# A change to a kernel

A Trainium2 kernel in Tile. Each change is traced through the code before it is run; then its result is given, and at the end why.

## The inputs

From the reference program:

~~~python
D_MODEL = 2048
BATCH = 1
SEQ = 256
DEPTH = 1
HEAD_DIM = 128
MIX_WIDTH = D_MODEL
FOURIER_WIDTH = MIX_WIDTH // 4
ATTN_WIDTH = MIX_WIDTH - FOURIER_WIDTH
N_Q_HEADS = ATTN_WIDTH // HEAD_DIM
GQA_GROUP = 3
N_KV_HEADS = N_Q_HEADS // GQA_GROUP
KV_WIDTH = N_KV_HEADS * HEAD_DIM
FOURIER_GROUP_DIM = 128
N_FOURIER_GROUPS = FOURIER_WIDTH // FOURIER_GROUP_DIM
IN_WIDTH = ATTN_WIDTH + 2 * KV_WIDTH + FOURIER_WIDTH
WINDOW = 128
BLOCK = 128
D_FF = ((8 * D_MODEL // 3 + 127) // 128) * 128
CONV_WIDTH = 3
EPS = 1e-6
NEG_INF = -1e30
kernel_name = "hybrid_window_gqa_fnet_convffn_block"
_drawn_inputs = setup_inputs
def setup_inputs(seed: int = 0) -> dict:
    key = jax.random.key(seed)
    ks = jax.random.split(key, 16)
    f32 = jnp.float32
    x = jax.random.normal(ks[0], (BATCH, SEQ, D_MODEL), f32)
    norm1_g = 1.0 + 0.02 * jax.random.normal(ks[1], (D_MODEL,), f32)
    w_in = jax.random.normal(ks[2], (D_MODEL, IN_WIDTH), f32) * D_MODEL ** -0.5
    sink = 0.5 * jax.random.normal(ks[3], (N_Q_HEADS,), f32)
    w_fourier = jax.random.normal(ks[4], (N_FOURIER_GROUPS, FOURIER_GROUP_DIM, FOURIER_GROUP_DIM), f32) * FOURIER_GROUP_DIM ** -0.5
    attn_out_g = 1.0 + 0.02 * jax.random.normal(ks[5], (ATTN_WIDTH,), f32)
    fourier_out_g = 1.0 + 0.02 * jax.random.normal(ks[6], (FOURIER_WIDTH,), f32)
    w_out = jax.random.normal(ks[7], (MIX_WIDTH, D_MODEL), f32) * MIX_WIDTH ** -0.5
    norm2_g = 1.0 + 0.02 * jax.random.normal(ks[8], (D_MODEL,), f32)
    w_up = jax.random.normal(ks[9], (D_MODEL, 2 * D_FF), f32) * D_MODEL ** -0.5
    dw_w = jax.random.normal(ks[10], (CONV_WIDTH, 1, D_FF), f32) * CONV_WIDTH ** -0.5
    dw_b = 0.02 * jax.random.normal(ks[11], (D_FF,), f32)
    w_down = jax.random.normal(ks[12], (D_FF, D_MODEL), f32) * D_FF ** -0.5
    normf_g = 1.0 + 0.02 * jax.random.normal(ks[13], (D_MODEL,), f32)
    return {"x": x, "norm1_g": norm1_g, "w_in": w_in, "sink": sink, "w_fourier": w_fourier,
            "attn_out_g": attn_out_g, "fourier_out_g": fourier_out_g, "w_out": w_out,
            "norm2_g": norm2_g, "w_up": w_up, "dw_w": dw_w, "dw_b": dw_b, "w_down": w_down,
            "normf_g": normf_g}
def setup_inputs(seed=0):
    import zlib
    import numpy as np
    out = dict(_drawn_inputs(seed))
    spreads = {}
    factors = {'attn_out_g': 4.24,
     'fourier_out_g': 7.13,
     'norm2_g': 4.707,
     'dw_b': 6.794,
     'normf_g': 2.775}
    for name, (base, spread) in spreads.items():
        noise = np.random.default_rng([zlib.crc32(name.encode()), seed]).standard_normal(out[name].shape)
        drawn = base * np.exp(spread * noise) if base else spread * noise
        out[name] = __import__('jax').numpy.asarray(drawn.astype(out[name].dtype))
    for name, factor in factors.items():
        out[name] = (out[name] * factor).astype(out[name].dtype)
    return out
~~~

## The kernel

This version passes the check below. Parts that the changes do not touch are left out, as marked.

~~~python
from contextlib import ExitStack
import concourse.bass as bass
import concourse.tile as tile
from concourse import mybir
from concourse._compat import with_exitstack
from concourse.masks import make_identity
F32 = mybir.dt.float32
F32R = mybir.dt.float32r
AF = mybir.ActivationFunctionType
ALU = mybir.AluOpType
P = 128
D = 2048
S = 256
NK = D // P
HD = 128
NH = 12
NKV = 4
GQA = 3
NG = 4
AW = NH * HD
FW = NG * P
DFF = 5504
NF = DFF // P
EPS = 1e-6
WINDOW = 128
FAR = 1e32
WARM = 10
V_G1, V_G2, V_GA, V_GF, V_DW, V_DB, V_SINK = 0, 16, 32, 44, 48, 177, 220
V_N = 232
def slopes():
    def pow2(n):
        start = 2.0 ** (-8.0 / n)
        return [start ** (i + 1) for i in range(n)]
    return pow2(8) + pow2(16)[0::2][: NH - 8]
QK_ORDER = []
for _g in range(NKV):
    QK_ORDER += [("k", _g)] + [("q", _g * GQA + _i) for _i in range(GQA)]
OPENING = {("q", 1): 4, ("q", 7): 4, ("q", 10): 4}
OPENING.update({("k", g): 4 for g in range(NKV)})
N_U, N_V, N_QK = 0, 4, 8
N_OUT = N_QK + len(QK_ORDER)
OUT_ORDER = [(0, 0), (1, 0), (0, 1), (1, 1), (0, 3), (0, 2), (1, 3), (1, 2)]
OUT_ORDER += [(c, k) for c in (2, 3) for k in range(4)]
GROUPS = [list(range(4))] + [list(range(k, k + 8)) for k in range(4, 36, 8)]
LATE = list(range(36, 40))
LAST = list(range(40, NF))
SETS = [(0, 2)] + [(g, c) for g in range(1, len(GROUPS)) for c in range(2)]
FIRST_SET, LAST_SET = {0: SETS[0], 1: SETS[0]}, {0: SETS[-2], 1: SETS[-1]}
PRODUCTS = {
# ... lines 50 to 53 left out
PATTERNS = ["uuu" + "su" + "suu" * 6] + ["uuu" + "su" * 13 + "s"] * 3
PATTERNS += ["uuu" + "su" * 11 + "lslslsl"]
def ff_items():
    def ups(tiles):
        return [(kind, j) for j in tiles for kind in ("gate", "val")]
    def products(g):
        return [("product", *s, p) for s in SETS if s[0] == g for p in PRODUCTS[s[1]]]
    items = ups(GROUPS[0])
    for g, pattern in enumerate(PATTERNS):
        end = g == len(GROUPS) - 1
        todo = {
            "u": ups(LATE + LAST if end else GROUPS[g + 1]),
            "s": products(g),
            "l": [("down", 0, c) for c in range(4)] if end else [],
        }
        items += [todo[c].pop(0) for c in pattern]
        assert not any(todo.values())
    return items + [("last", c) for c in range(4)]
@with_exitstack
# ... lines 73 to 81 left out
    w_up: bass.AP,
    w_down: bass.AP,
    w_down_late: bass.AP,
    w_down_last: bass.AP,
    normf_g: bass.AP,
    c_pos: bass.AP,
    c_chan: bass.AP,
    c_rel: bass.AP,
    out: bass.AP,
):
    nc = tc.nc
    SL = slopes()
    ctx.enter_context(tc.manual_schedule())
    base = ctx.enter_context(tc.tile_pool(name="base", bufs=1))
    wp = ctx.enter_context(tc.tile_pool(name="wp", bufs=1))
    dram = ctx.enter_context(tc.tile_pool(name="dram", bufs=1, space=bass.MemoryType.DRAM))
    mm = ctx.enter_context(tc.tile_pool(name="mm", bufs=4, space=bass.MemoryType.PSUM))
    dn = ctx.enter_context(tc.tile_pool(name="dn", bufs=4, space=bass.MemoryType.PSUM))
    def f32(ap):
        return ap.bitcast(F32)
    def in_turn(ap):
        return ap.rearrange("p (a e) -> p e a", a=2)
    def by_parity(ap):
        return ap.rearrange("p (e a) -> p a e", a=2)
    def from_halves(t, q):
        return t.rearrange("p (a q e) -> p q e a", a=2, q=2)[:, q]
    def bank(pool, name):
        return pool.tile([P, 512], F32, tag=pool.name, name=name)
    units = [(None, 2048, "first")] * N_V
    units += [(w_in[i - N_V], 2048, "first" if i < N_QK else "still") for i in range(N_V, 24)]
    units += [(w_out[i], 2048, "moving") for i in range(16)]
    n_front = len(units)
    items, up_index = ff_items(), {}
    FIRST_PRODUCT = min(n for n, it in enumerate(items) if it[0] == "product")
    for n, it in enumerate(items):
        if it[0] == "product":
            continue
        up_index[n] = len(units)
        if it[0] in ("gate", "val"):
            form = "still" if n < FIRST_PRODUCT else "thirds"
            units.append((w_up[2 * it[1] + (it[0] == "val")], 2048, form))
        elif it[0] == "down":
            units.append((w_down_late[4 * it[1] + it[2]], 2048, "product"))
        else:
            units.append((w_down_last[it[1]], 512 * len(LAST), "product"))
    RAW = 3
    raws, halves = {}, {}
    PLACES = {"still": (0, 16), "thirds": (0, 32), "first": (16, 16), "moving": (0, 0), "product": (28, 28)}
    def parts_tile(name, place):
        t = wp.tile([P, 2 * 2048 + 128], F32R, tag="parts", name=name, bufs=3)
        oh, ol = PLACES[place]
        return t[:, oh : oh + 2048], t[:, 2048 + ol : 4096 + ol]
    def load(i):
        if i < len(units) - 1 and i not in raws:
            src, n, _ = units[i]
            raws[i] = wp.tile([P, 2048], F32, tag="raw", name=f"raw{i}", bufs=RAW)
            nc.sync.dma_start(raws[i][:, 0:n], src)
    def split(i):
        if i >= len(units):
            return
        _, n, place = units[i]
        raw = raws[i][:, 0:n]
        hi, lo = (t[:, 0:n] for t in parts_tile(f"parts{i}", place))
        nc.scalar.activation(hi, raw, AF.Copy)
        nc.vector.tensor_tensor(lo, raw, f32(hi), ALU.subtract)
        halves[i] = hi, lo
        load(i + RAW)
        load_more(i + RAW)
    KS = S + 512
    front = ctx.enter_context(ExitStack())
    fr = front.enter_context(tc.tile_pool(name="front", bufs=1))
    u_raw = fr.tile([P, NK + NK * KS], F32, tag="u_raw", name="u_raw")
    g1 = u_raw[:, 0:NK]
    def load_u(k, n):
        s = slice(NK + k * KS if k else 0, NK + (k + n) * KS)
        nc.sync.dma_start(u_raw[:, s], u_in[:, s])
    U_LOADS = [1] * 6 + [2] * 5
    for n, size in enumerate(U_LOADS):
        load_u(sum(U_LOADS[:n]), size)
    vec = base.tile([P, V_N], F32, tag="vec", name="vec")
    xs = [base.tile([P, 2, 512], F32, tag=f"xs{c}", name=f"xs{c}") for c in range(4)]
    for i in range(RAW):
        load(N_V + i)
        for c in (0, 1) if i == 0 else (2, 3) if i == 1 else ():
            nc.sync.dma_start(xs[c], x[:, :, c * 512 : (c + 1) * 512])
    warm = base.tile([P, 2], F32, tag="warm", name="warm")
    nc.vector.memset(warm, 0.0)
    nc.scalar.activation(warm[:, 0:1], warm[:, 1:2], AF.Copy)
    ones = base.tile([P, P], F32, tag="ones", name="ones")
    nc.gpsimd.memset(ones, 1.0)
    half_pow = base.tile([P, 2], F32, tag="half_pow", name="half_pow")
    nc.gpsimd.memset(half_pow, -0.5)
    ident = base.tile([P, P], F32, tag="ident", name="ident")
    make_identity(nc, ident)
    ps = bank(dn, "ps_warm")
    for _ in range(WARM):
        nc.tensor.matmul(ps[:, 0:P], ones, ones, start=True, stop=True)
    def split_scaled(dst, src, g):
        hi, lo = dst
        nc.scalar.activation(hi, src, AF.Copy, scale=g)
        nc.vector.scalar_tensor_tensor(lo, src, g, f32(hi), ALU.mult, ALU.subtract)
    def hi_lo(t):
        return (t[:, q * S : (q + 1) * S].rearrange("p (a e) -> p a e", a=2) for q in range(2))
    def lo_by_half(t):
        t = t.rearrange("p (a q e) -> p q a e", a=2, q=2)
        return t[:, 0], t[:, 1]
    hT = []
    for c in range(4):
        t = base.tile([P, 4, 512], F32R, tag=f"hT{c}", name=f"hT{c}")
        hT.append(t)
    def hk(k):
        return hT[k // 4][:, k % 4, :]
    def block(t, part, b, halves):
        o = b * S + part * P if halves else part * S + b * P
        return t[:, o : o + P]
    ps_u = [bank(mm, f"ps_u{b}") for b in range(2)]
    def u_weights(k, n):
        if k % 4 == 0:
            halves[k // 4] = parts_tile(f"parts{k // 4}", "first")
        q = k % 4
        hi, lo = (t[:, 512 * q : 512 * (q + n)] for t in halves[k // 4])
        hi, lo = (t.rearrange("p (k f) -> p k f", f=512) for t in (hi, lo))
        raw = u_raw[:, NK + k * KS : NK + (k + n) * KS]
        raw = raw.rearrange("p (k f) -> p k f", f=KS)[:, :, S:KS]
# ... lines 206 to 211 left out
    def u_tokens(k):
        o = NK + k * KS
        raw = u_raw[:, o : o + S].rearrange("p (a e) -> p a e", a=2)
        split_scaled(lo_by_half(hk(k)), raw, g1[:, k : k + 1])
    def u_products(k):
        hi, lo = (t[:, k % 4 * 512 : (k % 4 + 1) * 512] for t in halves[k // 4])
        for n, (part, w) in enumerate([(0, hi), (1, hi), (0, lo)]):
            for b in range(2):
                nc.tensor.matmul(
                    ps_u[b], block(hk(k), part, b, True), in_turn(w),
                    start=k == 0 and n == 0, stop=k == NK - 1 and n == 2,
                )
    k = 0
    for size in U_LOADS:
        if k:
            u_tokens(k)
# ... lines 228 to 237 left out
    cat_pool = pa.enter_context(tc.tile_pool(name="cat", bufs=16))
    ph = pa.enter_context(tc.tile_pool(name="pa", bufs=1))
    chan = cat_pool.tile([P, 512], F32, tag="cat", name="chan")[:, 0 : 2 * P]
    wfs = cat_pool.tile([P, FW], F32, tag="cat", name="wfs")
    pos = cat_pool.tile([P, 512], F32, tag="cat", name="pos")
    Gs = [cat_pool.tile([P, FW], F32, tag="cat", name=f"G{c}") for c in range(2)]
    pos_hi = cat_pool.tile([P, 512], F32R, tag="cat", name="pos_hi")
    pos_lo = cat_pool.tile([P, 512], F32R, tag="cat", name="pos_lo")
    rel = cat_pool.tile([P, 512], F32, tag="cat", name="rel")
    chan_hl, wfs_hi, wfs_lo = (
        cat_pool.tile([P, 512], F32R, tag="cat", name=n) for n in ("chan_hl", "wfs_hi", "wfs_lo")
# ... lines 249 to 252 left out
    def load_more(i):
        if i == N_V + RAW:
            nc.sync.dma_start(vec[:, NK:V_N], vecs[:, NK:V_N])
            nc.sync.dma_start(rel, c_rel)
    def vcol(o, n=1):
        return vec[:, o : o + n]
    def rstd_of(ssq, width, name, n=2, r=None):
        var = base.tile([P, n], F32, tag="var" + name, name="var" + name)
        nc.vector.tensor_scalar(var, ssq, 1.0 / width, EPS, ALU.mult, ALU.add)
        if r is None:
            r = base.tile([P, n], F32, tag="rstd" + name, name="rstd" + name)
        nc.gpsimd.tensor_tensor(r, var, half_pow[:, 0:n], ALU.pow)
        return r
    def row_ssq(parts, t, c, b, name):
        junk = wp.tile([P, 512], F32, tag="junk", name=f"junk{name}{c}{b}")
        nc.scalar.activation(
            junk, t[:, b, :], AF.Square, accum_out=parts[:, b, c : c + 1]
        )
    def spread_diagonals(r, name):
        dgs = []
        for b in range(2):
            dg = base.tile([P, P], F32, tag=f"diag{b}", name=f"diag{name}{b}")
            nc.vector.tensor_scalar(dg, ident, r[:, b : b + 1], None, ALU.mult)
            dgs.append(dg)
        return dgs
    def spread_sums(dgs, name):
        ps = bank(dn, "ps_spread" + name)
        for b in range(2):
            nc.tensor.matmul(
                ps[:, b * P : (b + 1) * P], ones, dgs[b], start=True, stop=True
            )
        return ps
    def spread(r, dst, name):
        ps = spread_sums(spread_diagonals(r, name), name)[:, :S]
        nc.vector.tensor_copy(by_parity(dst), ps.rearrange("p (a e) -> p a e", a=2))
    def moving_weights(hi, lo, n, kk, act, b, ps, first, last, q0=0, halves=False):
        for q, k in enumerate(kk, q0):
            ah, al = (block(act(k), part, b, halves) for part in range(2))
            wh, wl = (in_turn(w[:, q * n : (q + 1) * n]) for w in (hi, lo))
            nc.tensor.matmul(ps, ah, wh, start=first and q == q0, stop=False)
            nc.tensor.matmul(ps, al, wh, start=False, stop=False)
            nc.tensor.matmul(
                ps, ah, wl, start=False, stop=last and q == q0 + len(kk) - 1
            )
    def still_weights(hi, lo, ps, kk, lag=0):
        todo = [("hi", k) for k in kk[: lag + 1]]
        for n, k in enumerate(kk):
            todo.append(("lo", k))
            todo += [("hi", q) for q in kk[lag + 1 + n : lag + 2 + n]]
        for part, k in todo:
            h = hT[k // 4][:, k % 4, :]
            s = slice(k * P, (k + 1) * P)
            if part == "hi":
                nc.tensor.matmul(ps, hi[:, s], in_turn(h), start=k == 0, stop=False)
            else:
                nc.tensor.matmul(
                    ps[:, 0:S], lo[:, s], in_turn(h)[:, 0:P], start=False, stop=k == NK - 1
                )
    def still_thirds(hi, lo, ps):
        for k in range(NK):
            h = hT[k // 4][:, k % 4, :]
            s = slice(k * P, (k + 1) * P)
            for n, (w, part) in enumerate([(hi, 0), (hi, 1), (lo, 0)]):
                nc.tensor.matmul(
                    ps[:, 0:S], w[:, s], in_turn(h)[:, part * P : (part + 1) * P],
                    start=k == 0 and n == 0, stop=k == NK - 1 and n == 2,
                )
    later = []
    def step(i, ahead=2):
        todo, later[:] = list(later), []
        for g in todo:
            next(g, None)
        split(i + ahead)
        for g in todo:
            for _ in g:
                pass
    before, beside, behind = {}, {}, {}
    def at(when, i, f, *a):
        when.setdefault(i, []).append((f, a))
    def run(when, i):
        for f, a in when.pop(i, []):
            f(*a)
    def unit(i, work):
        run(before, i)
        work(*halves.pop(i))
        run(beside, i)
        step(i)
        run(behind, i)
    split(4)
    split(5)
    ssq1 = base.tile([P, 2, 4], F32, tag="ssq1", name="ssq1")
    r1 = base.tile([P, 2], F32, tag="rstd1", name="rstd1")
    rq_neg = ph.tile([P, 2], F32, tag="rq_neg", name="rq_neg")
    rq_pos = ph.tile([P, 2], F32, tag="rq_pos", name="rq_pos")
    rq_inv = ph.tile([P, 2], F32, tag="rq_inv", name="rq_inv")
    sink_neg = ph.tile([P, NH], F32, tag="sink_neg", name="sink_neg")
    def token_sums(c):
        for b in range(2):
            row_ssq(ssq1, xs[c], c, b, "a")
    def token_scales():
        tot1 = base.tile([P, 2], F32, tag="tot1", name="tot1")
        nc.vector.tensor_reduce(tot1, ssq1, mybir.AxisListType.X, ALU.add)
        rstd_of(tot1, D, "1", r=r1)
    def query_scales():
        nc.vector.tensor_scalar(rq_neg, r1, -(HD**-0.5), None, ALU.mult)
        nc.vector.tensor_scalar(rq_pos, r1, HD**-0.5, None, ALU.mult)
        nc.vector.reciprocal(rq_inv, rq_pos)
    def rows_out(hi, lo, ps):
        for b in range(2):
            r = r1[:, b : b + 1]
            nc.scalar.activation(hi[:, b, :], ps[b], AF.Copy, scale=r)
            nc.vector.scalar_tensor_tensor(
                lo[:, b, :], ps[b], r, f32(hi[:, b, :]), ALU.mult, ALU.subtract
            )
    def row_parts(name):
        return [
            ph.tile([P, 2, FW], F32R, tag=f"{name}_{p}", name=f"{name}_{p}")
            for p in ("hi", "lo")
        ]
    u_hi, u_lo = row_parts("u")
    v_hi, v_lo = row_parts("v")
    r1b = ph.tile([P, S], F32, tag="r1b", name="r1b")
    for c in range(4):
        at(beside if c < 2 else behind, 4, token_sums, c)
    at(behind, 4, token_scales)
    at(beside, 5, rows_out, u_hi, u_lo, ps_u)
    at(behind, 5, query_scales)
    def key_scales():
        row = dram.tile([1, S], F32, tag="row", name="row1")
        nc.gpsimd.dma_start(row[0].rearrange("(p b) -> p b", p=P), r1)
        nc.gpsimd.dma_start(r1b, row[0].partition_broadcast(P))
    at(behind, 5, key_scales)
    cat = {}
    def feature_out(ps, slot, g, sq, first):
        t = cat_pool.tile([P, 512], F32R, tag="cat", name=f"cat{slot}")
        split_scaled(hi_lo(t), ps, g)
        cat[slot] = t
        one = sq if first else ph.tile([P, S], F32, tag="sq1", name=f"sq{slot}", bufs=1)
        nc.scalar.activation(one.rearrange("p (a e) -> p a e", a=2), ps, AF.Square)
        if not first:
            nc.gpsimd.tensor_tensor(sq, sq, one, ALU.add)
    sums, r_af = {}, {}
    def total(sq, part):
        ps = bank(dn, "ps_tot" + part)
        for b in range(2):
            nc.tensor.matmul(
                ps[:, b : b + 1], sq[:, b * P : (b + 1) * P], ones[:, 0:1],
                start=True, stop=True,
            )
        sums[part] = ps
    def total_scale(part, width):
        r_af[part] = rstd_of(sums.pop(part)[:, 0:2], width, part)
    held = {}
    def fourier_parts():
        for t, lo in ((chan_hl[:, 0 : 2 * P], chan_hl[:, 2 * P :]), (wfs_hi, wfs_lo)):
            src = chan if lo is not wfs_lo else wfs
            nc.scalar.activation(t, src, AF.Copy)
            nc.vector.tensor_tensor(lo, src, f32(t), ALU.subtract)
    def fourier_positions():
        nc.scalar.activation(pos_hi, pos, AF.Copy)
        nc.vector.tensor_tensor(pos_lo, pos, f32(pos_hi), ALU.subtract)
    def fourier_weights():
        for part in range(2):
            ps = held["g", part] = bank(dn, f"ps_g{part}")
            for n, (o, w) in enumerate([(0, wfs_hi), (2 * P, wfs_hi), (0, wfs_lo)]):
                a = chan_hl[:, o + part * P : o + (part + 1) * P]
                nc.tensor.matmul(ps, a, in_turn(w), start=n == 0, stop=n == 2)
    def fourier_weights_out():
        for part in range(2):
            nc.scalar.activation(Gs[part], held.pop(("g", part)), AF.Copy)
    H = S // 2
    us = []
    def fourier_rows():
        for g in range(NG):
            ps = held["f", g] = bank(dn, f"ps_f{g}")
            for b in range(2):
                for n, (u, w) in enumerate(
                    [(u_hi, pos_hi), (u_hi, pos_lo), (u_lo, pos_hi)]
                ):
                    nc.tensor.matmul(
                        ps[:, 0:S], u[:, b, g * P : (g + 1) * P], from_halves(w, b),
                        start=b == 0 and n == 0, stop=b == 1 and n == 2,
                    )
    def fourier_rows_out():
        for g in range(NG):
            t = ph.tile([P, 512], F32, tag="sc", name=f"uf{g}", bufs=4)[:, 0:S]
            if g % 2:
                nc.scalar.activation(t, held.pop(("f", g))[:, 0:S], AF.Copy)
            else:
                nc.vector.tensor_copy(t, held.pop(("f", g))[:, 0:S])
            us.append(t)
    sq_f = ph.tile([P, S], F32, tag="sqf", name="sq_f")
    def fourier_channels(g):
        ps = held["y", g] = bank(dn, f"ps_y{g}")
        for part, o, n in ((0, 0, H + 1), (1, H + 1, H - 1)):
            nc.tensor.matmul(
                ps[:, o : o + n], Gs[part][:, g * P : (g + 1) * P],
                us[g][:, o : o + n], start=True, stop=True,
            )
    def fourier_channels_copy(g):
        h = held["h", g] = ph.tile([P, S], F32, tag="tmp", name=f"yh{g}", bufs=2)
        nc.scalar.activation(h, held.pop(("y", g))[:, 0:S], AF.Copy)
    def fourier_channels_join(g):
        h = held.pop(("h", g))
        y = held["y", g] = ph.tile([P, S], F32, tag="add", name=f"y{g}", bufs=2)
        nc.vector.tensor_tensor(y[:, 1:H], h[:, 1:H], h[:, H + 1 : S], ALU.add)
        nc.vector.tensor_tensor(
            y[:, H + 1 : S], h[:, H - 1 : 0 : -1], h[:, S - 1 : H : -1], ALU.subtract
        )
        nc.vector.tensor_copy(y[:, 0 : H + 1 : H], h[:, 0 : H + 1 : H])
    def fourier_channels_out(g):
        y = by_parity(held.pop(("y", g)))
        feature_out(y, NH + g, vcol(V_GF + g), sq_f, g == 0)
    def distances():
        for b in range(2):
            s = slice(b * S, (b + 1) * S)
            nc.vector.tensor_scalar(rel[:, s], rel[:, s], rq_inv[:, b : b + 1], None, ALU.mult)
        nc.vector.tensor_scalar(sink_neg, vcol(V_SINK, NH), -1.0, None, ALU.mult)
    at(beside, 6, fourier_parts)
    at(beside, 5, fourier_positions)
    at(before, 8, fourier_weights)
    at(beside, 8, fourier_weights_out)
    at(before, 7, fourier_rows)
    at(beside, 7, fourier_rows_out)
    at(beside, 8, lambda: rows_out(v_hi, v_lo, ps_v))
    at(behind, 8, distances)
    def fourier_channels_steps():
        for g in range(NG):
            i = 9 + g
            at(beside, i, fourier_channels_copy, g)
            at(beside, i + 1, fourier_channels_join, g)
            at(behind, i + 1, fourier_channels_out, g)
        at(beside, 15, total_scale, "f", FW)
    ps_v = [bank(mm, f"ps_v{b}") for b in range(2)]
    for c in range(4):
        def work(hi, lo):
            for b in range(2):
                moving_weights(
                    hi, lo, 512, range(4 * c, 4 * c + 4), hk, b, ps_v[b], c == 0, c == 3,
                    halves=True,
                )
        unit(N_V + c, work)
    qk_sb, st = {}, {}
    sq_a = ph.tile([P, S], F32, tag="sq", name="sq_a")
    def qk_out(kind, h, ps):
        tmp = ph.tile([P, S], F32, tag="tmp", name=f"tmp_{kind}{h}", bufs=2)
        nc.scalar.activation(tmp, ps[:, S : 2 * S], AF.Copy)
        add = ph.tile([P, S], F32, tag="add", name=f"add_{kind}{h}", bufs=2)
        nc.vector.tensor_tensor(add, ps[:, 0:S], tmp, ALU.add)
        if kind == "k":
            nc.vector.tensor_tensor(add, add, r1b, ALU.mult)
        st["add", kind, h] = add
    def qk_parts(kind, h):
        add = st.pop(("add", kind, h))
        t = ph.tile([P, 512], F32R, tag=f"{kind}T", name=f"{kind}T{h}", bufs=2)
        if kind == "k":
            hi, lo = (
                t.rearrange("p (a q b r) -> p q a b r", a=2, q=2, b=2)[:, q] for q in range(2)
# ... lines 511 to 514 left out
        else:
            split_scaled(hi_lo(t), by_parity(add), -1.0 / float(SL[h]))
        qk_sb[kind, h] = t
    def scores(h):
        ps = st["s", h] = bank(dn, f"ps_s{h}")
        qT, kT = qk_sb.pop(("q", h)), qk_sb["k", h // GQA]
        for b in range(2):
            for n, (qo, part) in enumerate([(0, 0), (0, 1), (S, 0)]):
                nc.tensor.matmul(
                    ps[:, b * S : (b + 1) * S],
                    qT[:, qo + b * P : qo + (b + 1) * P],
                    from_halves(kT, part),
                    start=n == 0,
                    stop=n == 2,
                )
    def scores_out(h):
        ps = st.pop(("s", h))
        sc = ph.tile([P, 512], F32, tag="sc", name=f"sc{h}", bufs=4)
        mx = ph.tile([P, 2], F32, tag="mx", name=f"mx{h}", bufs=2)
        neg = ph.tile([P, 2], F32, tag="neg", name=f"neg{h}", bufs=2)
# ... lines 535 to 541 left out
        nc.vector.tensor_scalar(neg, neg, sink_neg[:, h : h + 1], None, ALU.min)
        st["sc", h] = sc, neg
    def exps(h):
        sc, neg = st["sc", h]
        sm = ph.tile([P, 2], F32, tag="sm", name=f"sm{h}", bufs=2)
        ex = ph.tile([P, 2], F32, tag="ex", name=f"ex{h}", bufs=2)
        for b in range(2):
            s = slice(b * S, (b + 1) * S)
            nc.scalar.activation(
                sc[:, s], sc[:, s], AF.Exp, scale=rq_pos[:, b : b + 1],
                bias=neg[:, b : b + 1], accum_out=sm[:, b : b + 1],
            )
        nc.scalar.activation(ex, neg, AF.Exp, bias=vcol(V_SINK + h))
        st["sc", h] = sc, sm, ex
    def weigh(h):
        sc, sm, ex = st["sc", h]
        nc.vector.tensor_tensor(sm, sm, ex, ALU.add)
        nc.vector.reciprocal(ex, sm)
        for b in range(2):
            s = slice(b * S, (b + 1) * S)
            nc.vector.tensor_scalar(sc[:, s], sc[:, s], ex[:, b : b + 1], None, ALU.mult)
    def turn(h):
        ps = st["t", h] = bank(dn, f"ps_t{h}")
        sc = st.pop(("sc", h))[0]
        for sb in range(2):
            for b in range(2):
                nc.tensor.transpose(
                    ps[:, b * S + sb * P : b * S + (sb + 1) * P],
                    sc[:, b * S + sb * P : b * S + (sb + 1) * P],
                    ident,
                )
    def turn_out(h):
        ps = st.pop(("t", h))
        pt = [
            ph.tile([P, 512], F32R, tag=f"pt{q}", name=f"pt{q}{h}", bufs=2)
            for q in range(2)
        ]
        nc.scalar.activation(pt[0], ps, AF.Copy)
        nc.vector.tensor_tensor(pt[1], ps, f32(pt[0]), ALU.subtract)
        st["p", h] = pt
    def values(h):
        g = h // GQA
        pt = st.pop(("p", h))
        ps = st["o", h] = bank(dn, f"ps_o{h}")
        for sb in range(2):
            for n, (v, q) in enumerate([(v_hi, 0), (v_hi, 1), (v_lo, 0)]):
                nc.tensor.matmul(
                    ps[:, 0:S],
                    v[:, sb, g * HD : (g + 1) * HD],
                    from_halves(pt[q], sb),
                    start=sb == 0 and n == 0,
                    stop=sb == 1 and n == 2,
                )
    def values_out(h):
        ps = by_parity(st.pop(("o", h))[:, 0:S])
        feature_out(ps, h, vcol(V_GA + h), sq_a, h == 0)
    slot_of = {kh: N_QK + n for n, kh in enumerate(QK_ORDER)}
    for i in range(N_QK, N_OUT + 8):
        heads = {i - s: h for (kind, h), s in slot_of.items() if kind == "q"}
        new = [kh for kh, s in slot_of.items() if i - s == 1]
        if i - 9 in range(NG):
            at(before, i, fourier_channels, i - 9)
        if 5 in heads:
            at(before, i, values, heads[5])
        if 4 in heads:
            at(before, i, turn, heads[4])
        if i == 15:
            at(before, i, total, sq_f, "f")
        if 2 in heads:
            at(before, i, scores, heads[2])
        if 3 in heads:
            at(beside, i, weigh, heads[3])
        for kind, h in new:
            at(beside, i, lambda k=kind, h=h: qk_out(k, h, st.pop(("ps", k, h))))
        if 4 in heads:
            at(beside, i, turn_out, heads[4])
        for kind, h in new:
            at(beside, i, qk_parts, kind, h)
        if 5 in heads:
            at(beside, i, values_out, heads[5])
        if 2 in heads:
            at(beside, i, scores_out, heads[2])
            at(behind, i, exps, heads[2])
    fourier_channels_steps()
    for n, (kind, h) in enumerate(QK_ORDER):
        def work(hi, lo):
            ps = st["ps", kind, h] = bank(mm, f"ps_{kind}{h}")
            still_weights(hi, lo, ps, range(NK), lag=OPENING.get((kind, h), 0))
        unit(N_QK + n, work)
    hT2 = []
    ssq2 = base.tile([P, 2, 4], F32, tag="ssq2", name="ssq2")
    added = set()
    def out_add(c, part, ps):
        for b in range(2):
            xb = xs[c][:, b, :]
            nc.vector.scalar_tensor_tensor(
                xb, ps[b], r_af[part][:, b : b + 1], xb, ALU.mult, ALU.add
            )
    def out_sums(c):
        for b in range(2):
            row_ssq(ssq2, xs[c], c, b, "b")
    def out_post(c, part, ps):
        out_add(c, part, ps)
        yield
        out_sums(c)
    def turn_x(c):
        turn_x_out(c, turn_x_in(c))
    def turn_x_in(c):
        pss = []
        for q2 in range(2):
            ps = bank(dn, f"ps_x{c}{q2}")
            for q in range(2):
                for b in range(2):
                    k4 = 2 * q2 + q
                    nc.tensor.transpose(
                        ps[:, q * S + b * P : q * S + (b + 1) * P],
                        xs[c][:, b, k4 * P : (k4 + 1) * P],
# ... lines 659 to 662 left out
    def turn_x_out(c, pss):
        t = base.tile([P, 4, 512], F32R, tag=f"hT{c}", name=f"hU{c}")
        for k4 in range(4):
            ps = pss[k4 // 2][:, k4 % 2 * S : (k4 % 2 + 1) * S]
            ps = ps.rearrange("p (a e) -> p a e", a=2)
            split_scaled(lo_by_half(t[:, k4, :]), ps, vcol(V_G2 + 4 * c + k4))
        hT2.append(t)
    at(before, N_OUT + 6, total, sq_a, "a")
    at(beside, N_OUT + 6, total_scale, "a", AW)
    ps_a = {}
    for n, (c, kq) in enumerate(OUT_ORDER):
        i = N_OUT + n
        def work(hi, lo):
            if kq == 0:
                ps_a[c] = [bank(mm, f"ps_a{c}{b}") for b in range(2)]
            if kq == 3:
                ps_a[c, "f"] = [bank(dn, f"ps_ff{c}{b}") for b in range(2)]
            ps = ps_a[c] if kq < 3 else ps_a[c, "f"]
            for b in range(2):
                moving_weights(
                    hi, lo, 512, range(4 * kq, 4 * kq + 4), cat.get, b, ps[b],
                    kq in (0, 3), kq in (2, 3),
                )
        unit(i, work)
        if kq >= 2:
# ... lines 688 to 691 left out
            if n == len(OUT_ORDER) - 1:
                later.append(out_post(c, part, ps))
                continue
            at(behind if (c, kq) == (0, 2) else beside, i + 1, out_add, c, part, ps)
            if last:
                at(behind, i + 1, out_sums, c)
                at(before, i + 2, lambda c=c: st.update({("x", c): turn_x_in(c)}))
                at(beside, i + 2, lambda c=c: turn_x_out(c, st.pop(("x", c))))
    pa.close()
    assert not (before or beside or behind), (before, beside, behind)
    fp = ctx.enter_context(tc.tile_pool(name="fp", bufs=2))
    hT[:] = hT2
    r2b = fp.tile([P, S], F32, tag="r2b", name="r2b", bufs=1)
    parts = {}
    gate_out, sums_of, act = {}, {}, {}
    def scaled_sum(ps, name, whole):
        add = fp.tile([P, S], F32, tag="fadd", name=f"fa_{name}", bufs=3)
# ... lines 709 to 716 left out
        tmp = fp.tile([P, 512], F32, tag="ftmp", name=f"ft_{name}", bufs=1)[:, 0:S]
# ... lines 718 to 721 left out
    def add_scaled(xb, u, b):
        nc.vector.scalar_tensor_tensor(xb, u, r2[:, b : b + 1], xb, ALU.mult, ALU.add)
    def gate_conv(j):
        ga = sums_of.pop(f"g{j}")
        w = [vcol(V_DW + 3 * j + i) for i in range(3)]
        cv = fp.tile([P, S], F32, tag="cv", name=f"cv{j}")
        nc.scalar.activation(cv, ga, AF.Identity, bias=vcol(V_DB + j), scale=w[1])
        nc.vector.scalar_tensor_tensor(
            cv[:, 1:S], ga[:, 0 : S - 1], w[0], cv[:, 1:S], ALU.mult, ALU.add
        )
        nc.vector.scalar_tensor_tensor(
            cv[:, 0 : S - 1], ga[:, 1:S], w[2], cv[:, 0 : S - 1], ALU.mult, ALU.add
        )
        gate_out[j] = cv
    def gate_gelu(j):
        cv = gate_out[j]
        nc.scalar.activation(cv, cv, AF.Gelu)
    def val_mult(j):
        va, ge = sums_of.pop(f"v{j}"), gate_out.pop(j)
        if j >= LATE[0]:
            if j == LAST[-1]:
                act[j] = fp.tile([P, 512], F32R, tag="ftmp", name=f"act_{j}", bufs=1)
            elif j % 2 == 0:
                pair = fp.tile([P, 2, 512], F32R, tag="va", name=f"act_{j}", bufs=3)
# ... lines 746 to 751 left out
        if q == 0:
            parts[g, k] = fp.tile([P, 4, S], F32, tag="va", name=f"va{g}k{k}", bufs=3)
        o = parts[g, k][:, q, :].rearrange("p (a e) -> p a e", a=2)
        nc.vector.tensor_tensor(o, by_parity(va), by_parity(ge), ALU.mult)
    def act_parts(j):
        (hi, lo), va = hi_lo(act[j]), by_parity(sums_of.pop(j))
        nc.scalar.activation(hi, va, AF.Copy)
        nc.vector.tensor_tensor(lo, va, f32(hi), ALU.subtract)
    PLACE = {"P1": (0, 0), "P2": (1, 0), "N4": (1, 1)}
    PLACE.update({"N5": (1, 1), "P6": (0, 0), "P7": (0, 1), "N3": (1, 0)})
    def block_of(g, name):
        k, t = PLACE[name]
        return parts[g, k][:, 0 : len(GROUPS[g]) // 2, t * P : (t + 1) * P]
    def operand(g, name):
        o = fp.tile([P, 2, 4, P], F32R, tag=f"op_{name}", name=f"op_{name}", bufs=1)
        o = o[:, :, 0 : len(GROUPS[g]) // 2]
        a = block_of(g, name)
        nc.scalar.activation(o[:, 0], a, AF.Copy)
        nc.vector.tensor_tensor(o[:, 1], a, f32(o[:, 0]), ALU.subtract)
        parts[name] = o
    def operand_sums(g, half):
        a00, a10, a01, a11 = (block_of(g, n) for n in ("P1", "P7", "P2", "N4"))
        tt = nc.vector.tensor_tensor
        if half == 0:
            tt(a11, a10, a11, ALU.subtract)
            tt(a10, a00, a10, ALU.subtract)
        else:
            tt(a00, a11, a00, ALU.subtract)
            tt(a01, a00, a01, ALU.add)
    ring, ring_tiles = [(g, c, w) for g, c in SETS for w in "abdc"], {}
    ring_next = [0]
    def weights_of(g, c, w):
        return w_down[SETS.index((g, c)) * 4 + "abcd".index(w)]
    def ring_load():
        if ring_next[0] < len(ring):
            key = ring[ring_next[0]]
            ring_next[0] += 1
            ring_tiles[key] = fp.tile([P, 2048], F32, tag="rawd", name="rawd%d%d%s" % key)
            nc.sync.dma_start(ring_tiles[key], weights_of(*key))
    pending = []
    def split_product(g, c, p):
        raw = {w: ring_tiles.get((g, c, w)) for w in "abcd"}
# ... lines 794 to 806 left out
        elif p == "N4":
            pending.append(lambda: first_sums(*SETS[SETS.index((g, c)) + 1]))
    def load_last():
        i = len(units) - 1
        raws[i] = fp.tile([P, 2048], F32, tag="sumw", name=f"raw{i}", bufs=1)
        nc.sync.dma_start(raws[i][:, 0 : units[i][1]], units[i][0])
    def first_sums(g, c):
        a, b = ring_tiles[g, c, "a"], ring_tiles[g, c, "b"]
        x = ring_tiles["x"] = fp.tile([P, 2048], F32, tag="sumw", name=f"sumw{g}{c}", bufs=1)
        nc.vector.tensor_tensor(x, a, b, ALU.add)
        nc.gpsimd.dma_start(b, weights_of(g, c, "d"), accum_op=ALU.add)
    def split_item(n):
        if n >= len(items):
            return
        it = items[n]
        if n in up_index:
            split(up_index[n])
            if pending:
                pending.pop(0)()
        else:
            while pending:
                pending.pop(0)()
            split_product(*it[1:])
    def ff_step(n):
        todo, later[:] = list(later), []
        for f in todo:
            next(f, None)
        run(beside, n)
        split_item(n + 2)
        for f in todo:
            for _ in f:
                pass
        run(behind, n)
    def up_posts(n, kind, j, ps):
        if kind == "gate":
            at(beside, n + 1, scaled_sum, ps, f"g{j}", n >= FIRST_PRODUCT)
            at(beside, n + 2, gate_conv, j)
            at(behind, n + 2, gate_gelu, j)
        else:
            at(beside, n + 1, scaled_sum, ps, f"v{j}", n >= FIRST_PRODUCT)
            at(beside, n + 2, val_mult, j)
            ends = [n for n, tiles in enumerate(GROUPS) if j == tiles[-1]]
            if ends:
                g = ends[0]
                at(behind, n + 1, operand, g, "P1")
                at(behind, n + 2, operand, g, "N4")
                at(behind, n + 3, operand_sums, g, 0)
                at(behind, n + 4, operand, g, "P7")
                at(behind, n + 4, operand, g, "P2")
                at(behind, n + 5, operand_sums, g, 1)
                at(behind, n + 5, operand, g, "N5")
                at(behind, n + 6, operand, g, "N3")
                at(behind, n + 7, operand, g, "P6")
            if j >= LATE[0]:
                at(behind, n + 2, act_parts, j)
    held = {(c, p): bank(dn, f"ps_{p}_{c}") for c in range(2) for p in ("P1", "N5")}
    Z = {
        (c, p): fp.tile([P, 512], F32, tag=f"z_{p}{c}", name=f"z_{p}{c}", bufs=1)
        for c in range(2)
        for p in ("P6", "P7")
    }
    def product_out(g, c, p, ps):
        tt = nc.vector.tensor_tensor
        if p in ("P6", "P7"):
            z = Z[c, p]
            if g == 0:
                nc.scalar.activation(z, ps, AF.Copy)
            else:
                tt(z, ps, z, ALU.add)
        else:
            n, t = {"P2": (0, 0), "N3": (1, 0), "N4": (0, 1)}[p]
            add_scaled(xs[2 * n + c][:, t, :], ps, t)
    def shared_out(c):
        p1, n5, u, p7 = held[c, "P1"], held[c, "N5"], Z[c, "P6"], Z[c, "P7"]
        x00, x10, x01, x11 = (xs[2 * n + c][:, t, :] for n in range(2) for t in range(2))
        w = wp.tile([P, 512], F32, tag="junk", name=f"sum01_{c}")
# ... lines 883 to 892 left out
        add_scaled(x11, w, 1)
    def by_parts(ps, o, hi, lo, first, last, tiles, step, at):
        for p in range(tiles):
            s = slice(p * step + at, p * step + at + 512)
            wh, wl = in_turn(hi[:, s]), in_turn(lo[:, s])
            end = last and p == tiles - 1
            nc.tensor.matmul(ps, o[:, 0, p, :], wh, start=first and p == 0, stop=False)
            nc.tensor.matmul(ps, o[:, 1, p, :], wh, start=False, stop=False)
            nc.tensor.matmul(ps, o[:, 0, p, :], wl, start=False, stop=end)
    def down_out(c, pss):
        for b in range(2):
            add_scaled(xs[c][:, b, :], pss[b], b)
    ssq3 = base.tile([P, 2, 5], F32, tag="ssq3", name="ssq3")
    def square_sum(c, b, part, o, n):
        junk = wp.tile([P, 512], F32, tag="junk", name=f"junkc{c}{b}{part}")
        nc.scalar.activation(
            junk[:, 0:n], xs[c][:, b, o : o + n], AF.Square,
            accum_out=ssq3[:, b, part : part + 1],
        )
    def gain(c, b):
        xb = xs[c][:, b, :]
        nc.gpsimd.tensor_tensor(xb, xb, gfb[:, c * 512 : (c + 1) * 512], ALU.mult)
    def last_post(c, b, ps, o=0, n=512, part=None):
        add_scaled(xs[c][:, b, o : o + n], ps, b)
        square_sum(c, b, c if part is None else part, o, n)
    def most_of(b, n):
        tot = base.tile([P, 1], F32, tag=f"tot3{b}", name=f"tot3{b}")
        nc.vector.tensor_reduce(tot, ssq3[:, b, 0:n], mybir.AxisListType.X, ALU.add)
        var = base.tile([P, 1], F32, tag=f"part3{b}", name=f"part3{b}")
        nc.vector.tensor_scalar(var, tot, 1.0 / D, EPS, ALU.mult, ALU.add)
        return var
    def last_scale(b, n, var):
        v = base.tile([P, 1], F32, tag=f"var3{b}", name=f"var3{b}")
        nc.vector.scalar_tensor_tensor(
            v, ssq3[:, b, n : n + 1], 1.0 / D, var, ALU.mult, ALU.add
        )
        r = base.tile([P, 1], F32, tag=f"rstd3{b}", name=f"rstd3{b}")
        nc.gpsimd.tensor_tensor(r, v, half_pow[:, 0:1], ALU.pow)
        return r
# ... lines 932 to 942 left out
            nc.sync.dma_start(rows[:, c * 512 : (c + 1) * 512], y)
            yield
    pair = []
    for q in range(2):
        kind, j = items[q]
        ps = bank(mm, f"ps_{kind}{j}")
        pair.append((ps, *halves.pop(n_front + q)))
        still_weights(*pair[q][1:], ps, range(12))
        if q == 0:
            ff_step(0)
            turn_x(3)
            hT[:] = hT2
    for ps, hi, lo in pair:
        still_weights(hi, lo, ps, range(12, NK))
    tot2 = base.tile([P, 2], F32, tag="tot2", name="tot2")
    nc.vector.tensor_reduce(tot2, ssq2, mybir.AxisListType.X, ALU.add)
    r2 = rstd_of(tot2, D, "2")
    spread(r2, r2b, "2")
    ff_step(1)
    up_posts(1, *items[0], pair[0][0])
    up_posts(2, *items[1], pair[1][0])
    for n, it in enumerate(items):
        if n < 2:
            continue
        if it[0] == "last":
            break
        if n in (FIRST_PRODUCT - 9, FIRST_PRODUCT - 8):
            ring_load()
        if n == FIRST_PRODUCT - 6:
            pending.append(lambda: first_sums(*SETS[0]))
        if it[0] in ("gate", "val"):
            kind, j = it
            ps = bank(mm, f"ps_{kind}{j}")
            if n < FIRST_PRODUCT:
                still_weights(*halves.pop(up_index[n]), ps, range(NK), lag=4 if n == 2 else 0)
            else:
                still_thirds(*halves.pop(up_index[n]), ps)
            ff_step(n)
            up_posts(n, kind, j, ps)
            continue
        if it[0] == "product":
            kind, g, c, p = it
            hi, lo = halves.pop(it)
            both = c == 2
            shape = (2, 1024) if both else (4, 512)
            for cc in (0, 1) if both else (c,):
                o = 512 * cc if both else 0
                if (cc, p) in held:
                    first, end = (g, c) == FIRST_SET[cc], (g, c) == LAST_SET[cc]
                    by_parts(held[cc, p], parts[p], hi, lo, first, end, *shape, o)
                    continue
                ps = bank(mm, f"ps_{p}{g}{cc}")
                by_parts(ps, parts[p], hi, lo, True, True, *shape, o)
                at(beside, n + 1, product_out, g, cc, p, ps)
            if (g, c) == LAST_SET.get(c) and p == "P6":
                todo = shared_out(c)
                for m in (1, 3, 5):
                    at(behind, n + m, next, todo, None)
        else:
            kind, g, c = it
            hi, lo = halves.pop(up_index[n])
            ps = [bank(mm, f"ps_l{g}{c}{b}") for b in range(2)]
            for b in range(2):
                moving_weights(hi, lo, 512, LATE, act.get, b, ps[b], True, True)
            at(beside, n + 1, down_out, c, ps)
            if (g, c) == (0, 0):
                gfb = base.tile([P, D], F32, tag="hT0", name="gfb")
# ... lines 1010 to 1012 left out
    def split_last(c):
        raw, n = raws[i + c], 512 * len(LAST)
        o = PLACES["product"][0]
        hi, lo = halves[i + c] = [
            fp.tile([P, 2048], F32R, tag="rawd", name=f"{h}{i + c}")[:, o : o + n]
            for h in ("hi", "lo")
        ]
        nc.scalar.activation(hi[:, 0:n], raw[:, 0:n], AF.Copy)
        nc.vector.tensor_tensor(lo[:, 0:n], raw[:, 0:n], f32(hi[:, 0:n]), ALU.subtract)
    def last_product(c, b, o=0, n=512, part=None):
        hi, lo = halves[i + c]
        ps = bank(dn, f"ps_e{c}{b}{o}")[:, 0:n]
        for q, k in enumerate(LAST):
            wh, wl = (
# ... lines 1027 to 1056 left out
def _layout(inp):
    import numpy as np
    f = lambda a: np.ascontiguousarray(np.asarray(a), dtype=np.float32)
    x = f(inp["x"]).reshape(P, 2, D)
    by_parity = np.arange(S).reshape(P, 2).T.reshape(-1)
    def in_turn(w):
        return f(w).reshape(*w.shape[:-1], -1, 256, 2).swapaxes(-1, -2).reshape(w.shape)
    def tiles(v):
        return f(v).reshape(-1, P).T
    def moving(w, cols):
        return in_turn(w[:, cols]).reshape(-1, 4, P, cols.stop - cols.start).transpose(
            0, 2, 1, 3
        ).reshape(-1, P, 4 * (cols.stop - cols.start))
    def still(w, c0):
        return f(w[:, c0 : c0 + P]).reshape(-1, P, P).transpose(1, 0, 2).reshape(1, P, -1)
    w_in = np.asarray(inp["w_in"])
    start = {"q": 0, "k": AW}
    kv = NKV * HD
    win = np.concatenate(
        [moving(w_in, slice(AW + kv, AW + 2 * kv))]
        + [still(w_in, start[t] + h * HD) for t, h in QK_ORDER]
    )
    u0 = AW + 2 * kv
# ... lines 1080 to 1088 left out
    wup = np.concatenate(
        [still(w_up, o + j * P) for j in range(NF) for o in (0, DFF)]
    )
    w_dn = np.asarray(inp["w_down"])
    def rows_by(tiles, cols, width=512):
        w = in_turn(w_dn[tiles[0] * P : (tiles[-1] + 1) * P, cols : cols + width])
        return w.reshape(len(tiles), P, width).transpose(1, 0, 2).reshape(P, -1)
    downs = []
    for g, c in SETS:
        half = len(GROUPS[g]) // 2
        width = 1024 if c == 2 else 512
        for k in (GROUPS[g][0], GROUPS[g][half]):
            for n in (0, 1024):
                downs.append(rows_by(range(k, k + half), n + (0 if c == 2 else 512 * c), width))
    late = [rows_by(LATE, 512 * c) for c in range(4)]
    dw = f(inp["dw_w"]).reshape(3, NF, P).transpose(2, 1, 0).reshape(P, 3 * NF)
    sink = np.broadcast_to(f(inp["sink"])[None, :], (P, NH))
# ... lines 1106 to 1137 left out
def kernel(**inputs):
# ... lines 1139 to 1142 left out
    for name, a in _layout(inputs).items():
        arrays[f"in_{name}"] = a
        args.append(nc.dram_tensor(f"in_{name}", a.shape, F32, kind="ExternalInput").ap())
    args.append(nc.dram_tensor("out_y", (S, D), F32, kind="ExternalOutput").ap())
# ... lines 1147 to 1151 left out
~~~

## The check

Each version is built for the chip and then run in the instruction-level simulator with its race detector on. The run must end, and the outputs must be finite and agree with the reference within bounds. A version can fail by a data race, a semaphore race, a deadlock, NaN or inf, wrong values, a read of memory that it has not written, or a refusal by the build. The simulator fills memory that was never written with NaN and refuses most reads of bytes that still belong to an earlier tile. Tile gives a tile its slot at its first write; tiles of one tag take their slots in the order in which the code first writes them, while other ready work may be reordered; a deadlock over slots is found when the kernel is built.

## Change 1, to the kernel above

~~~diff
--- before.py
+++ after.py
@@ -112,13 +112,15 @@
     units += [(w_out[i], 2048, "moving") for i in range(16)]
     n_front = len(units)
     items, up_index = ff_items(), {}
+    def in_thirds(j):
+        return j >= LATE[0]
     FIRST_PRODUCT = min(n for n, it in enumerate(items) if it[0] == "product")
     for n, it in enumerate(items):
         if it[0] == "product":
             continue
         up_index[n] = len(units)
         if it[0] in ("gate", "val"):
-            form = "still" if n < FIRST_PRODUCT else "thirds"
+            form = "thirds" if in_thirds(it[1]) else "still"
             units.append((w_up[2 * it[1] + (it[0] == "val")], 2048, form))
         elif it[0] == "down":
             units.append((w_down_late[4 * it[1] + it[2]], 2048, "product"))
@@ -155,7 +157,7 @@
     def load_u(k, n):
         s = slice(NK + k * KS if k else 0, NK + (k + n) * KS)
         nc.sync.dma_start(u_raw[:, s], u_in[:, s])
-    U_LOADS = [1] * 6 + [2] * 5
+    U_LOADS = [1] * 8 + [2] * 4
     for n, size in enumerate(U_LOADS):
         load_u(sum(U_LOADS[:n]), size)
     vec = base.tile([P, V_N], F32, tag="vec", name="vec")
@@ -384,11 +386,11 @@
     at(behind, 5, key_scales)
     cat = {}
     def feature_out(ps, slot, g, sq, first):
+        one = sq if first else ph.tile([P, S], F32, tag="sq1", name=f"sq{slot}", bufs=1)
+        nc.scalar.activation(one.rearrange("p (a e) -> p a e", a=2), ps, AF.Square)
         t = cat_pool.tile([P, 512], F32R, tag="cat", name=f"cat{slot}")
         split_scaled(hi_lo(t), ps, g)
         cat[slot] = t
-        one = sq if first else ph.tile([P, S], F32, tag="sq1", name=f"sq{slot}", bufs=1)
-        nc.scalar.activation(one.rearrange("p (a e) -> p a e", a=2), ps, AF.Square)
         if not first:
             nc.gpsimd.tensor_tensor(sq, sq, one, ALU.add)
     sums, r_af = {}, {}
@@ -582,7 +584,7 @@
     def values(h):
         g = h // GQA
         pt = st.pop(("p", h))
-        ps = st["o", h] = bank(dn, f"ps_o{h}")
+        ps = st["o", h] = bank(mm, f"ps_o{h}")
         for sb in range(2):
             for n, (v, q) in enumerate([(v_hi, 0), (v_hi, 1), (v_lo, 0)]):
                 nc.tensor.matmul(
@@ -609,19 +611,22 @@
             at(before, i, total, sq_f, "f")
         if 2 in heads:
             at(before, i, scores, heads[2])
+        for kind, h in new:
+            if kind == "q":
+                at(beside, i, lambda k=kind, h=h: qk_out(k, h, st.pop(("ps", k, h))))
+        if 4 in heads:
+            at(beside, i, turn_out, heads[4])
         if 3 in heads:
             at(beside, i, weigh, heads[3])
         for kind, h in new:
-            at(beside, i, lambda k=kind, h=h: qk_out(k, h, st.pop(("ps", k, h))))
-        if 4 in heads:
-            at(beside, i, turn_out, heads[4])
-        for kind, h in new:
+            if kind == "k":
+                at(beside, i, lambda k=kind, h=h: qk_out(k, h, st.pop(("ps", k, h))))
             at(beside, i, qk_parts, kind, h)
-        if 5 in heads:
-            at(beside, i, values_out, heads[5])
         if 2 in heads:
             at(beside, i, scores_out, heads[2])
             at(behind, i, exps, heads[2])
+        if 5 in heads:
+            at(beside, i, values_out, heads[5])
     fourier_channels_steps()
     for n, (kind, h) in enumerate(QK_ORDER):
         def work(hi, lo):
@@ -839,11 +844,11 @@
         run(behind, n)
     def up_posts(n, kind, j, ps):
         if kind == "gate":
-            at(beside, n + 1, scaled_sum, ps, f"g{j}", n >= FIRST_PRODUCT)
+            at(beside, n + 1, scaled_sum, ps, f"g{j}", in_thirds(j))
             at(beside, n + 2, gate_conv, j)
             at(behind, n + 2, gate_gelu, j)
         else:
-            at(beside, n + 1, scaled_sum, ps, f"v{j}", n >= FIRST_PRODUCT)
+            at(beside, n + 1, scaled_sum, ps, f"v{j}", in_thirds(j))
             at(beside, n + 2, val_mult, j)
             ends = [n for n, tiles in enumerate(GROUPS) if j == tiles[-1]]
             if ends:
@@ -973,7 +978,7 @@
         if it[0] in ("gate", "val"):
             kind, j = it
             ps = bank(mm, f"ps_{kind}{j}")
-            if n < FIRST_PRODUCT:
+            if not in_thirds(j):
                 still_weights(*halves.pop(up_index[n]), ps, range(NK), lag=4 if n == 2 else 0)
             else:
                 still_thirds(*halves.pop(up_index[n]), ps)
~~~

### Trace

1. The diff, hunk by hunk.
 a. `in_thirds(j)` returns `j >= LATE[0]`, that is j >= 36. The unit form of an up tile now depends on j, not on n against FIRST_PRODUCT. It touches the `parts` placement offsets.
 b. `U_LOADS` goes from [1]*6+[2]*5 to [1]*8+[2]*4. It touches `u_raw` DMA slices and the u loop.
 c. `feature_out`: the Square into `one` now comes before the `cat` tile and `split_scaled`.
 d. `values` takes its bank from `mm`, not `dn`.
 e. Order of the `beside` entries: q `qk_out`, `turn_out`, `weigh`, k `qk_out`, `qk_parts`, `scores_out`, `values_out`.
 f. `up_posts` passes `in_thirds(j)` as `whole`.
 g. The main loop picks `still_weights` or `still_thirds` by `in_thirds(j)`.

2. U_LOADS. Sum old: 6+10 = 16; new: 8+8 = 16 = NK. The k starts are 0..7, 8, 10, 12, 14. `u_weights(k, n)` makes a new parts tile when k % 4 == 0 and slices `512*q : 512*(q+n)`. Starts 8 and 12 have q=0, n=2, and 10 and 14 have q=2, n=2, ending at 2048. No pair crosses a group of four. In the old list the pairs start at 6, 8, 10, 12, 14, so the same alignment holds. k=0 and k=4 both start a load of their own. `load_u(0,1)` still covers g1. Lines 228 to 237 of the loop are left out; the sizes 1 and 2 both occurred before, and size 1 at k=6 and 7 is q=2, 3 with n=1, which the printed slices admit. This one closes.

3. The item order decides which tiles change form. GROUPS[0] is tiles 0..3, giving 8 items. PATTERNS[0] is "uuusu"+"suu"*6: u count 3+1+12 = 16, for group 1's 8 tiles. So FIRST_PRODUCT = 8+3 = 11. Previously items n < 11 (tiles 0..3, gate and val of tile 4, gate of tile 5) were "still", and later ones were thirds. Now tiles 0..35 are "still" and 36..42 "thirds". Patterns 1 to 3 bring 16 u each ("uuu"+13), and the last has 3+11 = 14 for LATE+LAST = 7 tiles. GROUPS has 5 entries, 0 to 3, 4 to 11, 12 to 19, 20 to 27, 28 to 35, which totals 36 tiles. Consistent.

4. Do form, matmul kind and post agree for each item? Unit form: `in_thirds(it[1])`. Matmul: `if not in_thirds(j)`. Post: `in_thirds(j)` as `whole`. Items 0 and 1 (tile 0) go through the pair path with `still_weights`, and `up_posts(1, *items[0], ...)` passes False for j=0. Before, n=1 and 2 gave False as well. There was an old subtlety: `up_posts(n,...)` and the loop use the same n, so those matched too. All three agree.

5. What `whole` means: `still_weights` writes all 512 columns of the bank for hi and adds lo×hi into [0:S], while `still_thirds` writes only [0:S]. So `whole=True` must mean the sum is complete in 0:S, and False the two halves get joined through `ftmp`. The body of `scaled_sum` is left out, but the pairing False↔still and True↔thirds is the passing one. PSUM start flags: first matmul `start=k==0` over 512 columns with lag 0: todo is hi0, lo0, hi1, lo1... hi0 starts, lo0 accumulates, and stop sits on lo 15, the last. With kk[:1] then "lo",0, "hi",1: fine.

6. The `ftmp` tag: bufs=1, [P,512] F32. It is now used up to tile 35 by the non-whole posts. The other user is `act_42` (`j == LAST[-1]`), made in the last val's `val_mult` and written by `act_parts`. Tiles 36..42 are thirds. Does a thirds post take `ftmp`? The line `tmp = fp.tile(... tag="ftmp")` lies among hidden lines, probably after an early return for `whole`; either way act_42 comes last of all, after gate 42 and val 42 have posted `scaled_sum` at n+1 before `val_mult` at n+2. No `ftmp` tile is made afterwards, so no later tile waits for act_42's release. Every tmp is consumed in its own call, so the one slot rotates without a cycle.

7. Do thirds/still placements hold? "still": (0,16), lo at 2048+16 to 4112 within 4224 columns. "thirds": (0,32). Both fit. The places shift operand addresses only. The parts tag has bufs=3 and 'halves' are popped one per unit as before.

8. `mm` banks in the feed-forward part: each up item takes one of four mm banks, read by `scaled_sum` at beside n+1. The bank count per item is unchanged. Matmul width 512 fits one bank. Two engines on one bank: Tile's bank tracking orders them.

9. `values` in `mm`. mm has 4 bufs. Item i: which mm tiles are made? `unit(i)` runs `before` first: values(h) takes an mm bank, then the work takes one for ps of the slot. So two per q or k unit at most. Release: ps_kh allocated at i is read by `qk_out` at i+1 beside. ps_o allocated at i before, read by `values_out` at i beside. Sequence in steady state: o_i, k_i, o_{i+1}, k_{i+1}, o_{i+2}. o_{i+2} reuses o_i's slot, which was read at i beside; k_{i+2} reuses k_i, read at i+1 beside. The instructions are all earlier in program order, so no cycle.

10. The start: at unit 8, ps_v0 and ps_v1 still live? `rows_out(v_hi, v_lo, ps_v)` is at beside 8. ps_u at beside 5. Order: u0,u1,v0,v1,k8(slot of u0),k9(u1),k10(v0): v read at beside 8. First q slot is 9, values at 9+5 = 14, far after. Between, four slots rotate. Fine.

11. The end: heads at 5 reach i = 23+5 = 28 = N_OUT+4, N_OUT=24. OUT_ORDER: n=0 (0,0) takes ps_a0 ×2 in mm, held until (0,2) at n=5. n=1 (1,0) takes ps_a1 ×2, held until (1,2), n=7. So from unit 25 all four mm banks are held by open accumulations. When are values run after that? QK_ORDER's last q is h=11 in slot 8+15 = 23, h=10 slot 22, h=9 slot 21. values at slot+5: h=9 at 26, h=10 at 27, h=11 at 28. values(9) runs in `before` of unit 26, after work of unit 25 took the fourth bank.

12. Are these four really live at 26? ps_a[0] is written at units 24 (0,0), 26 (0,1), and 29 (0,2), with `kq in (0, 3)` starting and `kq in (2, 3)` stopping. The reader `out_add` comes at behind of unit 30 ((0,2): n=5, i=29, i+1=30). ps_a[1]: 25, 27, 31, read at 32. So ps_o9, first written in unit 26 before its work, needs an mm slot that is released only after unit 30.

13. Does unit 29's work depend on values(9)? `cat.get` for (0,2) is k in 8..11, so `act(9)` reads cat[9], which `values_out(9)` makes from ps_o9. So the matmul of (0,2) needs ps_o9's data, ps_o9 needs a bank, and the bank frees only after (0,2) and its `out_add`. Besides, TensorE issues in queue order: the values(9) matmuls stand before unit 26's. A cycle.

14. Could the slot order rescue it? ps_o9 first write follows ps_a10, ps_a11's first writes in code order; tiles of one tag get slots in that order. Alternatively ps_a1 could be delayed, but code order puts it first. Total mm tiles live: 2+2+1 = 5 against bufs=4. The tag is `pool.name`, so all share. Is the previous dn version consistent? dn holds x, s, t, o, all transient, so those constants fit before.

15. The rest. `feature_out`: Square reads ps as before, `sq1` bufs=1, read by gpsimd add; for first, `one = sq`. Only order changes. In e, q `qk_out` makes `tmp`, `add` tiles (bufs=2) before `weigh`; `qk_parts` follows in the same unit and pops st["add"] set by `qk_out`. `weigh(h)` at slot+3 precedes `turn` at slot+4. `values_out` after `scores_out` frees later, still within the unit. These hold.

16. Weighing. The certain fault is step 13: at unit 26 `ps_o9` asks for a fifth `mm` bank while ps_a0 and ps_a1 hold four until matmuls that depend on cat[9]. It does not depend on schedule, and Tile reports it as a slot deadlock during the build. Nothing earlier fails. The forecast is a deadlock.

Verdict before the run: it deadlocks (chance of passing: 4 in 100).

### Result

The version deadlocked.

~~~text
DeadlockException: Deadlock detected!
Tile ps_o9_1870 (needed by I-1871, InstMatmult from kernel.py::590) is waiting for a slot of tag 'mm' of pool 'mm' (bufs=4); all of that tag's slots are held by ps_a00_1747, ps_a01_1748, ps_a10_1819, ps_a11_1820.
Tile raw31_1923 (needed by I-1924, InstDMACopy from kernel.py::140) is waiting for a slot of tag 'raw' of pool 'wp' (bufs=3); all of that tag's slots are held by raw28_1725, raw29_1800, raw30_1863.
If the tiles on a line above must be live at the same time, raise bufs= for their tag or give some of them another tag.
  line 1152, in kernel: with tile.TileContext(nc) as tc:
~~~

## Trying a fix

Steps 11 to 13 found it: `ps_o9_1870` is the fifth `mm` bank, against `ps_a00`, `ps_a01`, `ps_a10`, `ps_a11`; `raw31` merely queues behind it. Only heads 9 to 11 meet four held banks, so their `values` banks must return to `dn`; heads 0 to 8 can keep `mm`.

~~~diff
--- before.py
+++ after.py
@@ -585,5 +585,5 @@
         g = h // GQA
         pt = st.pop(("p", h))
-        ps = st["o", h] = bank(mm, f"ps_o{h}")
+        ps = st["o", h] = bank(mm if h < NH - GQA else dn, f"ps_o{h}")
         for sb in range(2):
             for n, (v, q) in enumerate([(v_hi, 0), (v_hi, 1), (v_lo, 0)]):
~~~

Unit 24 needs `ps_q11`, `ps_o8`, `ps_a00` and `ps_a01`, exactly four `mm` banks; the first two are read beside it, before unit 25 writes the `ps_a1` pair. In `dn`, unit 28 needs `ps_o11` and two `ps_ff` banks, three of four, as before the change. A second fault in the reordered steps or the hidden body of `scaled_sum` remains possible, but no printed line shows one. Chance of passing: 88 in 100.

The patched version passed the check.

The pass confirms that no other fault in change 1, the reordered posts and hidden `scaled_sum` included, stops the check; it proves no hunk alone, and the patched version was not run on a chip. The patch cures the fault and gives up `mm` for heads 9 to 11. "Must return to `dn`" is too strong: moving `ps_a` accumulators would be another place to mend, untried. That `raw31` "merely queues behind it" is likely, not proven.

## Why change 1 failed

The deciding rule comes from the code (`bufs=4`, one tag per pool) and from the message: a tile needs a free slot of its tag. If the release of every slot of the tag waits for the result of the tile that asks for one, none ever comes free.

Before the change, `values` drew on `dn`, where no accumulator of the output product is open at units 26 and 27, and `ps_ff` opens only in unit 28's work, after `values(11)`. So `cat[9]` to `cat[11]` never waited for the `ps_a` banks.

On a chip. The build stops while the instructions are being ordered, so no program exists and nothing reaches a chip.

The trace in hindsight. Steps 11 to 13 decided it, with the right cause; units 24, 25, 26, 29 and 30 recount correctly. Step 14 is false in "dn holds x, s, t, o, all transient": `dn` also holds `ps_g`, `ps_f`, `ps_y`, `ps_tot` and, from unit 28, the accumulators `ps_ff`, whose sums close within their unit but whose banks are held until `out_add`; later it holds `ps_P1` and `ps_N5`, which stay open over the down products. The conclusion stands without it. Step 2 rested in part on left-out lines of the load loop, steps 5 and 6 on the left-out body of `scaled_sum` ("probably after an early return"), and step 15 on `qk_parts`, partly left out. The patched version keeps the load list, the `in_thirds` forms and the new posting order, so its pass settles those doubts for the check.

To carry over. When a short-lived tile moves to another pool, count that pool's live tiles at the last iterations too, where the next phase has already opened long accumulations, and check whether the release of their banks needs the moved tile's result.
